# A change to a kernel

A Trainium2 kernel in Tile for eight cores. Each change is traced through the code before it is run; then its result is given, and at the end why.

## The inputs

From the reference program:

~~~python
D_MODEL = 1024
BATCH = 1
SEQ = 256
DEPTH = 2
PLE_DIM = 256
MIX_WIDTH = D_MODEL
RET_HEAD_DIM = 128
RET_HEADS = (MIX_WIDTH // 2) // RET_HEAD_DIM
RET_WIDTH = RET_HEADS * RET_HEAD_DIM
MOBA_HEAD_DIM = 128
MOBA_HEADS = (MIX_WIDTH - RET_WIDTH) // MOBA_HEAD_DIM
MOBA_WIDTH = MOBA_HEADS * MOBA_HEAD_DIM
SPLIT_SIZES = [RET_WIDTH] * 4 + [MOBA_WIDTH] * 4
IN_WIDTH = sum(SPLIT_SIZES)
RET_CHUNK = 128
MOBA_BLOCK = 256
MOBA_TOPK = 3
MOBA_Q_CHUNK = 64
N_BUCKETS = 32
MAX_DISTANCE = 2048
ROPE_THETA = 10000.0
EPS = 1e-6
NEG_INF = -1e30
kernel_name = "hymba_retention_moba_hybrid"
_drawn_inputs = setup_float32
def setup_float32(seed: int = 0) -> dict:
    key = jax.random.key(0)
    ks = jax.random.split(key, 12)
    f = jnp.float32
    nrm = jax.random.normal
    return {
        "x": nrm(ks[0], (BATCH, SEQ, D_MODEL), f),
        "p": nrm(ks[1], (DEPTH, BATCH, SEQ, PLE_DIM), f),
        "norm_g": 1.0 + 0.02 * nrm(ks[2], (DEPTH, D_MODEL), f),
        "w_in": nrm(ks[3], (DEPTH, D_MODEL, IN_WIDTH), f) * D_MODEL ** -0.5,
        "ret_norm_g": 1.0 + 0.02 * nrm(ks[4], (DEPTH, RET_WIDTH), f),
        "q_norm_g": 1.0 + 0.02 * nrm(ks[5], (DEPTH, MOBA_HEAD_DIM), f),
        "k_norm_g": 1.0 + 0.02 * nrm(ks[6], (DEPTH, MOBA_HEAD_DIM), f),
        "rel_bias": 0.5 * nrm(ks[7], (N_BUCKETS, MOBA_HEADS), f),
        "w_out": nrm(ks[8], (DEPTH, MIX_WIDTH, D_MODEL), f) * MIX_WIDTH ** -0.5,
        "w_ple": nrm(ks[9], (DEPTH, PLE_DIM, D_MODEL), f) * PLE_DIM ** -0.5,
        "ple_norm_g": 1.0 + 0.02 * nrm(ks[10], (DEPTH, D_MODEL), f),
        "w_ple_gate": nrm(ks[11], (DEPTH, D_MODEL, D_MODEL), f) * D_MODEL ** -0.5,
    }
def setup_float32(seed=0):
    import zlib
    import numpy as np
    out = dict(_drawn_inputs(seed))
    spreads = {}
    factors = {'ret_norm_g': 5.927,
     'q_norm_g': 8.0,
     'k_norm_g': 8.0,
     'ple_norm_g': 4.621,
     'rel_bias': 5.015}
    for name, (base, spread) in spreads.items():
        noise = np.random.default_rng([zlib.crc32(name.encode()), seed]).standard_normal(out[name].shape)
        drawn = base * np.exp(spread * noise) if base else spread * noise
        out[name] = __import__('jax').numpy.asarray(drawn.astype(out[name].dtype))
    for name, factor in factors.items():
        out[name] = (out[name] * factor).astype(out[name].dtype)
    return out
def setup_inputs():
    return {k: jnp.asarray(v).astype(jnp.bfloat16) for k, v in setup_float32(0).items()}
~~~

## The kernel

This version passes the check below. Parts that the changes do not touch are left out, as marked.

~~~python
import contextlib
import math
import ml_dtypes
import numpy as np
import concourse.bass as bass
from concourse import mybir
BF = mybir.dt.bfloat16
F32 = mybir.dt.float32
I32 = mybir.dt.int32
AF = mybir.ActivationFunctionType
OP = mybir.AluOpType
GROUPS = [list(range(8))]
EPS = 1e-6
S = 256
ALL = ("core_a", "core_b", "hbm")
DM = 1024
def input_shard_spec():
    return {
        "w_in": (None, None, "core_a"),
        "rel_bias": (None, ("core_b", "hbm")),
        "ret_norm_g": (None, ("core_b", "hbm")),
        "w_out": (None, None, ALL),
        "w_ple_gate": (None, None, ALL),
        "w_ple": (None, None, ALL),
        "ple_norm_g": (None, ALL),
    }
NCOL = 24
F_TAB = NCOL + 256 + 256
# ... lines 29 to 31 left out
    half = 64
# ... lines 33 to 70 left out
def bucket_onehot():
    oh = np.zeros((33, 384), np.float32)
    for k in range(384):
        dist = 255 - k
        if dist < 0:
            oh[32, k] = 1.0
        elif dist < 16:
            oh[dist, k] = 1.0
        else:
            v = np.float32(np.log(np.float32(dist) / np.float32(16))) / np.float32(math.log(2048 / 16)) * np.float32(16)
            oh[min(31, 16 + int(v)), k] = 1.0
    return oh
LAT = {
# ... lines 84 to 89 left out
class Plan:
    def __init__(self, nbanks=7):
        self.ops, self.lastw, self.readers = [], {}, {}
        self.nbanks = nbanks
    def add(self, eng, cost, reads, writes, fn, q=0.0, net=False, bias=0.0, gate=False):
        r, w = reads.split(), writes.split()
        if eng == "P":
            cost = 0.03 + cost * 0.62
        preds = set()
        for n in r + w:
            if n in self.lastw:
                preds.add(self.lastw[n])
        for n in w:
            preds.update(self.readers.get(n, ()))
        i = len(self.ops)
        for n in w:
            self.lastw[n] = i
            self.readers[n] = []
        for n in r:
            if n not in w:
                self.readers.setdefault(n, []).append(i)
        self.ops.append(dict(eng=eng, cost=cost, preds=preds, fn=fn, q=q, net=net, bias=bias, gate=gate,
                             banks=[n for n in dict.fromkeys(r + w) if n[0] == "#"]))
    def run(self, banks):
# ... lines 114 to 119 left out
        def tail(o):
            if not o["q"]:
                return o["cost"]
            return o["cost"] + o["q"] + (0.6 if o["net"] else 1.6)
        prio = [0.0] * n
        for i in reversed(range(n)):
            o = ops[i]
            best = 0.0
            for s_ in succ[i]:
                best = max(best, prio[s_] + (0.0 if o["q"] else LAT.get((o["eng"], ops[s_]["eng"]), 0.0)))
            prio[i] = best + tail(o) + o["bias"]
        uses = {}
        for i, o in enumerate(ops):
            for b in o["banks"]:
                uses[b] = uses.get(b, 0) + 1
        free = [(0.0, k) for k in range(self.nbanks)]
        held, lastuse = {}, {}
        npred = [len(o["preds"]) for o in ops]
        ready = [i for i in range(n) if npred[i] == 0]
        done = [0.0] * n
        fin = [0.0] * n
        te, qfree, order = {}, 0.0, []
        start = [0.0] * n
        def est(i):
            o = ops[i]
            t = te.get(o["eng"], T0[o["eng"]])
            for p in o["preds"]:
                if o["gate"] and ops[p]["net"]:
                    t = max(t, start[p] + ops[p]["cost"])
                    continue
                t = max(t, done[p] + (0.0 if ops[p]["q"] else LAT.get((ops[p]["eng"], o["eng"]), 0.0)))
            need = [b for b in o["banks"] if b not in held]
            if need:
                if len(need) > len(free):
                    return None
                t = max(t, sorted(free)[len(need) - 1][0] + 0.1)
            return t
        while ready:
            cand = [(e, i) for e, i in ((est(i), i) for i in ready) if e is not None]
            assert cand, "no PSUM bank free"
            e0, i0 = min(cand, key=lambda c: (c[0], -prio[c[1]]))
# ... lines 161 to 170 left out
            start[i] = e
            if eng == "P" and e < 5.0:
                o["cost"] = (o["cost"] - 0.03) / 0.62
            te[eng] = e + o["cost"]
            if o["q"]:
                qs = max(qfree, te[eng] + (0.45 if o["net"] else 0.65))
                qfree = qs + o["q"]
                done[i] = qfree + (0.15 if o["net"] else 0.96)
            else:
                done[i] = te[eng]
            for b in o["banks"]:
                if uses[b] == 0:
                    free.append((te[eng], held.pop(b)))
# ... lines 184 to 218 left out
def kernel(tc, ins, outs):
# ... lines 220 to 226 left out
    rope_d = nc.inline_tensor(np.ascontiguousarray(tabs[:, :, NCOL + 256:]).reshape(8 * 128, 256), name="core_rope")
# ... lines 228 to 230 left out
    with contextlib.ExitStack() as st:
        cp = st.enter_context(tc.sbuf_pool(name="const", bufs=1))
        ps = st.enter_context(tc.psum_pool(name="ps", bufs=1))
        banks = [ps.tile([128, 512], F32, name=f"bank{k}") for k in range(8)]
        def T(shape, dt, name):
            return cp.tile(shape, dt, name=name)
        x_sb = [T([128, DM], BF, f"x_sb{t}") for t in range(2)]
        wqk = [[T([128, 4, 2, 128], BF, f"wqk{l}{h}") for h in range(2)] for l in range(2)]
        wvz = [[T([128, 4, 2, 128], BF, f"wvz{l}{h}") for h in range(2)] for l in range(2)]
        wo = [T([128, 8, 128], BF, f"wo{l}") for l in range(2)]
        wg = [T([128, 8, 128], BF, f"wg{l}") for l in range(2)]
        wpl = T([128, 2, 2, 128], BF, "wpl")
        tab = T([128, NCOL], F32, "tab")
        mask = T([128, 256], BF, "mask")
        rope = T([128, 256], F32, "rope")
        ident = T([128, 128], BF, "ident")
        identf = T([128, 128], F32, "identf")
        oh = T([33, 384], BF, "oh")
        rb = T([33, 1], BF, "rb")
        vrow = T([16, 128], BF, "vrow")
        rows1 = T([1, 512], BF, "rows1")
# ... lines 252 to 255 left out
        ones = T([128, 128], BF, "ones")
        onesf = T([8, 128], F32, "onesf")
# ... lines 258 to 261 left out
        LT = [(l, t) for l in range(2) for t in range(2)]
        D = {}
        for l, t in LT:
            D["os", l, t] = T([128, 128], BF, f"os{l}{t}")
            D["oA", l, t] = T([128, 8, 128], BF, f"oA{l}{t}")
            D["x1s", l, t] = T([128, 128], BF, f"x1s{l}{t}")
            D["x1A", l, t] = T([128, 8, 128], BF, f"x1A{l}{t}")
            D["r1s", l, t] = T([1, 128], F32, f"r1s{l}{t}")
            D["r1A", l, t] = T([8, 128], F32, f"r1A{l}{t}")
            D["x2s", l, t] = T([128, 128], BF, f"x2s{l}{t}")
            D["x2A", l, t] = T([128, 8, 128], BF, f"x2A{l}{t}")
            if l == 0:
                D["r2s", l, t] = T([1, 128], F32, f"r2s{l}{t}")
                D["r2A", l, t] = T([8, 128], F32, f"r2A{l}{t}")
        for l in range(2):
            D["prs", l, 0] = T([2, 128], F32, f"prs{l}")
            D["prA", l, 0] = T([16, 128], F32, f"prA{l}")
        outs_ = [d[:] for (n, _, _), d in D.items() if n.endswith("A")]
        cc = st.enter_context(tc.collective(replica_groups=GROUPS, shared_outs=outs_, sems=len(outs_)))
        sems = list(cc.sems)
        st.enter_context(tc.manual_schedule())
        L = Plan()
        add = L.add
        def bf(bank, n):
            return bank[:].bitcast(BF)[:, 0:n]
        def gather(name, l, t, rows=False):
            def fn(B):
                o, i = D[name + "A", l, t], D[name + "s", l, t]
                sem = sems.pop(0)
                n = cc.remote_dma_broadcast_einops(
                    o[:], i[:], remote_sem=sem, repeat="R p f -> S (R p) f" if rows else "R p f -> S p R f")
                cc.wait_inc(sem, n, acquire=[o[:]])
            add("G", 0.06, f"{name}s{l}{t}", f"{name}A{l}{t} sent_{name}{l}{t}", fn, q=0.02 if rows else 0.73, net=True)
        def dma(eng, q, reads, writes, o, i, bias=0.0):
            e = {"S": sp, "A": a, "G": g}[eng]
            add(eng, {"S": 0.38, "A": 0.45, "G": 0.44}[eng], reads, writes, lambda B: e.dma_start(out=o, in_=i), q=q, bias=bias)
        reg = {}
        def get_pid(B):
            reg["pid"] = sp.partition_id()
            reg["hoff"] = (reg["pid"] % 4) * 128
        def ddma(q, writes, o, fi, reads=""):
            add("S", 0.46, "pid " + reads, writes, lambda B: sp.dma_start(out=o, in_=fi()), q=q)
        def load_win(l, dst, nm, j0, h, j):
            src = w_in[l].rearrange("(k q) (j c) -> q k j c", q=128, j=4)
            ddma(0.73, f"{nm}{l}{h}{j}", dst[l][h][:, :, j, :],
                 lambda: src[:, 4 * h:4 * h + 4, j0 + j, bass.ds(reg["hoff"], 128)])
        def load_sq(name, dst, nm, l, h):
            src = ins[name][l].rearrange("(k q) c -> q k c", q=128)
            dma("S", 0.73, "", f"{nm}{l}{h}", dst[l][:, 4 * h:4 * h + 4, :], src[:, 4 * h:4 * h + 4, :])
        def flat(ap):
            return ap.rearrange("l c -> (l c)").unsqueeze(0)
        fillw = T([128, 512], BF, "fillw")
        v.memset(fillw[:], 0.0)
        add("V", 0.05, "", "rb1", lambda B: v.memset(rb[32:33, :], -1e30))
        add("V", 0.14, "", "ones", lambda B: v.memset(ones[:], 1.0))
        add("V", 0.14, "", "onesf", lambda B: v.memset(onesf[:], 1.0))
        add("V", 0.05, "", "warm", lambda B: v.memset(warm[:], 0.0))
        add("G", 0.05, "", "mhalf", lambda B: g.memset(mhalf[:], -0.5))
        dma("A", 0.18, "", "ident", ident[:], id_d[:, :], bias=300.0)
        dma("A", 0.03, "", "vrow", vrow[:], ins["norm_g"][:, :].rearrange("l (k c) -> (l k) c", c=128), bias=250.0)
        dma("A", 0.76, "", "x1", x_sb[1][:], x[0, 128:256, :], bias=200.0)
        add("A", 1.4, "warm", "warm", lambda B: a.activation(warm[:], warm[:], AF.Exp), bias=150.0)
        dma("S", 0.76, "", "x0", x_sb[0][:], x[0, 0:128, :], bias=300.0)
        add("S", 0.95, "", "pid", get_pid, bias=200.0)
        for h in range(2):
            for j in range(2):
                load_win(0, wqk, "wqk", 0, h, j)
        ddma(0.07, "tab", tab[:], lambda: tabs_d[bass.ds(reg["pid"] * 128, 128), :])
        ddma(0.364, "rope", rope[:], lambda: rope_d[bass.ds(reg["pid"] * 128, 128), :])
        dma("G", 0.02, "", "rb0", rb[0:32, :], ins["rel_bias"][:, :], bias=150.0)
        dma("G", 0.07, "", "oh", oh[:], oh_d[:, :], bias=150.0)
        dma("G", 0.01, "", "rows1a", rows1[:].rearrange("o (l h c) -> o l h c", l=2, h=2)[:, :, 0, :], ins["q_norm_g"][:, :].unsqueeze(0), bias=140.0)
        dma("G", 0.01, "", "rows1b", rows1[:].rearrange("o (l h c) -> o l h c", l=2, h=2)[:, :, 1, :], ins["k_norm_g"][:, :].unsqueeze(0), bias=140.0)
        dma("S", 0.01, "", "rows2a", rows2[0:1, 0:256], flat(ins["ret_norm_g"][:, :]))
        dma("S", 0.01, "", "rows2b", rows2[0:1, 256:512], flat(ins["ple_norm_g"][:, :]))
        for h in range(2):
            for j in range(2):
                load_win(0, wvz, "wvz", 2, h, j)
        ddma(0.18, "mask", mask[:], lambda: mask_d[bass.ds(reg["pid"] * 128, 128), :])
        ddma(0.01, "grow", grow[:], lambda: ins["norm_g"][1:2, bass.ds(reg["pid"] * 128, 128)])
        for h in range(2):
            load_sq("w_out", wo, "wo", 0, h)
        ddma(0.364, "xo", xo[:], lambda: x[0].rearrange("(t q) d -> q t d", t=2)[:, :, bass.ds(reg["pid"] * 128, 128)])
        dma("S", 0.18, "", "identf", identf[:], idf_d[:, :])
        for l in range(2):
            dma("S", 0.38, "", f"p{l}", p_sb[:, l], p[l, 0].rearrange("(t q) d -> q t d", t=2))
# ... lines 348 to 352 left out
        add("V", 0.08, "#gT", "gT", lambda B: v.tensor_copy(gT[:], bf(B["#gT"], 16)))
# ... lines 354 to 356 left out
        def emit_xt(t):
            for hf in range(2):
                nm = f"#xt{t}{hf}"
                def tr(B, hf=hf, nm=nm):
                    for k in range(4):
                        c = (4 * hf + k) * 128
                        pe.transpose(bf(B[nm], 512)[:, k * 128:(k + 1) * 128], x_sb[t][:, c:c + 128], ident[:])
                def ev(B, hf=hf, nm=nm):
                    v.tensor_tensor(
                        xT[t][:, 4 * hf:4 * hf + 4, :], bf(B[nm], 512).rearrange("q (k c) -> q k c", k=4),
                        gT[:, 4 * hf:4 * hf + 4].unsqueeze(2).to_broadcast([128, 4, 128]), OP.mult)
# ... lines 368 to 375 left out
        add("V", 0.46, "#bps", "bsb", lambda B: v.tensor_copy(bsb[:], B["#bps"][0:1, 0:384]))
        row = bsb[:]
        skew = bass.AP(tensor=row.tensor, offset=row.offset + 127, ap=[list(row.ap[0]), [-1, 128], [1, 256]])
        dma("S", 0.364, "bsb", "tb", tb[:], skew, bias=20.0)
        Ce = [[T([128, 2, 128], F32, f"ce{l}{t}") for t in range(2)] for l in range(2)]
        gqk1 = T([128, 256], F32, "gqk1")
        add("P", 0.43, "rows1a rows1b ones", "#grp", lambda B: pe.matmul(B["#grp"][:], ones[0:1, :], rows1[:], start=True, stop=True))
        def cs(t, i):
            o = t * 128 + i * 64
            return rope[:, o:o + 64]
        def cosb(t):
            return cs(t, 0).unsqueeze(1).to_broadcast([128, 4, 64])
        def grows(B, l):
            return B["#grp"][:, 256 * l:256 * l + 256]
        for t in range(2):
            add("V", 0.4, "#grp tab rope", f"ce0{t}", lambda B, t=t: v.scalar_tensor_tensor(
                Ce[0][t][:].rearrange("q h (a c) -> q (h a) c", a=2), grows(B, 0).rearrange("q (b c) -> q b c", b=4), f_c,
                cosb(t), OP.mult, OP.add))
        add("A", 0.36, "#grp tab", "gqk1", lambda B: a.activation(gqk1[:], grows(B, 1), AF.Copy, scale=f_c))
        def emit_ce1(t):
            add("G", 0.75, "gqk1 rope", f"ce1{t}", lambda B: g.tensor_tensor(
                Ce[1][t][:].rearrange("q h (a c) -> q (h a) c", a=2), gqk1[:].rearrange("q (b c) -> q b c", b=4), cosb(t), OP.add))
        Gn = T([128, 2, 128], F32, "Gn")
# ... lines 399 to 403 left out
        add("V", 0.45, "#grp2 tab", "Gn", lambda B: v.tensor_scalar(
            Gn[:].rearrange("q l c -> q (l c)"), B["#grp2"][:, 0:256], tab[:, 12:13], tab[:, 7:8], OP.mult, OP.add))
        add("A", 0.27, "#grp2", "plb", lambda B: a.copy(plb[:].rearrange("q l c -> q (l c)"), B["#grp2"][:, 256:512]))
        add("P", 0.06, "grow ident", "#gown", lambda B: pe.transpose(bf(B["#gown"], 1), grow[:], ident[0:1, 0:1]))
        add("V", 0.07, "#gown", "gown", lambda B: v.tensor_copy(gown[:], bf(B["#gown"], 1)))
# ... lines 409 to 412 left out
        rpl = T([128, 4], F32, "rpl")
        def ple(l, go):
            for t in range(2):
                nm, pp = f"#pt{l}{t}", f"#pp{l}{t}"
                def tr(B, t=t, nm=nm):
                    for k in range(2):
                        pe.transpose(bf(B[nm], 256)[:, k * 128:(k + 1) * 128], p_sb[:, l, t, k * 128:(k + 1) * 128], ident[:])
                def mm(B, t=t, pp=pp):
                    for k in range(2):
                        pe.matmul(B[pp][:, 0:128], pT[:, l, k, t * 128:(t + 1) * 128], wpl[:, l, k, :], start=(k == 0), stop=(k == 1))
                add("P", 0.21, f"p{l} ident {go}", nm, tr)
                add("A", 0.26, nm, f"pT{l}{t}", lambda B, t=t, nm=nm: a.copy(
                    pT[:, l, :, t * 128:(t + 1) * 128], bf(B[nm], 256).rearrange("q (k c) -> q k c", k=2)))
                add("P", 0.21, f"pT{l}{t} wpl{l}", pp, mm)
                add("A", 0.26, pp, f"pss{l}{t}", lambda B, t=t, pp=pp: a.activation(
                    jp[:], B[pp][:, 0:128], AF.Square, accum_out=pss[:, 2 * l + t:2 * l + t + 1]))
                add("V", 0.2, f"{pp} plb", f"e05{l}{t}", lambda B, t=t, pp=pp: v.tensor_tensor(
                    e05[l][t][:], B[pp][:, 0:128], plb[:, l, :], OP.mult))
            prn, rtn = f"#prp{l}", f"#rt{l}"
            add("P", 0.1, f"pss{l}0 pss{l}1 identf", prn, lambda B: pe.transpose(B[prn][0:2, 0:128], pss[:, 2 * l:2 * l + 2], identf[:]))
            add("V", 0.2, prn, f"prs{l}0", lambda B: v.tensor_copy(D["prs", l, 0][:], B[prn][0:2, 0:128]))
            gather("pr", l, 0, rows=True)
            add("P", 0.06, f"prA{l}0 tab", rtn, lambda B: pe.matmul(B[rtn][:, 0:2], D["prA", l, 0][:], tab[0:16, 16:18], start=True, stop=True))
            add("V", 0.07, rtn, f"wr{l}", lambda B: v.tensor_scalar(wr[:, 2 * l:2 * l + 2], B[rtn][:, 0:2], 4.0 / DM, 4.0 * EPS, OP.mult, OP.add))
            add("G", 0.66, f"wr{l} mhalf", f"rpl{l}", lambda B: g.tensor_tensor(
                rpl[:, 2 * l:2 * l + 2], wr[:, 2 * l:2 * l + 2], mhalf[:, 0:2], OP.pow))
            for t in range(2):
                c = 2 * l + t
                add("V", 0.2, f"rpl{l}", f"e05{l}{t}", lambda B, t=t, c=c: v.tensor_scalar(
                    e05[l][t][:], e05[l][t][:], rpl[:, c:c + 1], None, OP.mult))
        qkT = [T([128, 2, 256], BF, f"qkT{l}") for l in range(2)]
        vb = {(l, t): T([128, 128], BF, f"vb{l}{t}") for l, t in LT}
        def attention(l, t):
            s_ = f"{l}{t}"
            def TT(shape, dt, name):
                return T(shape, dt, name + s_)
            src = xT[t] if l == 0 else D["x2A", 0, t]
            def srcn(h):
                return f"xT{t}{h}" if l == 0 else f"x2A0{t}"
            qpn, vzn = "#qp" + s_, "#vz" + s_
            def proj(h, wt, nm):
                def fn(B):
                    for k in range(4 * h, 4 * h + 4):
                        pe.matmul(B[nm][:, 0:256], src[:, k, :], wt[l][h][:, k % 4].rearrange("q j c -> q (j c)"),
                                  start=(k == 0), stop=(k == 7))
                return fn
            for h in range(2):
                add("P", 0.85, f"{srcn(h)} wqk{l}{h}0 wqk{l}{h}1", qpn, proj(h, wqk, qpn))
            w, r, wB = TT([128, 1], F32, "w"), TT([128, 1], F32, "r"), TT([128, 2], F32, "wB")
            if l == 0:
                ssn = f"ssx{t}"
            else:
                ssn = "#sst" + s_
                add("P", 0.06, f"r2A0{t} onesf", ssn, lambda B: pe.matmul(
                    B[ssn][:, 0:1], D["r2A", 0, t][:], onesf[:, 0:1], start=True, stop=True))
            def wfn(B):
                ss = ssx[:, t:t + 1] if l == 0 else B[ssn][:, 0:1]
                v.tensor_scalar(w[:], ss, 4.0 / DM, 4.0 * EPS, OP.mult, OP.add)
            add("V", 0.07, ssn, "w" + s_, wfn)
            add("V", 0.13, f"w{s_} tab", "wB" + s_, lambda B: v.tensor_scalar(wB[:], tab[:, 2 * t:2 * t + 2], w[:], None, OP.mult))
            add("G", 0.505, f"w{s_} mhalf", "r" + s_, lambda B: g.tensor_tensor(r[:], w[:], mhalf[:, 0:1], OP.pow))
            ssqk, jk, sqk = TT([128, 2], F32, "ssqk"), TT([128, 128], BF, "jk"), TT([128, 2], F32, "sqk")
            for h in range(2):
                add("A", 0.26, qpn, f"ssqk{s_}{h}", lambda B, h=h: a.activation(
                    jk[:], B[qpn][:, h * 128:(h + 1) * 128], AF.Square, accum_out=ssqk[:, h:h + 1]))
            add("V", 0.13, f"ssqk{s_}0 ssqk{s_}1 wB{s_} tab", f"arg{s_}", lambda B: v.scalar_tensor_tensor(
                ssqk[:], ssqk[:], tab[:, 6:7], wB[:], OP.mult, OP.add))
            add("G", 0.66, f"arg{s_} mhalf", f"sqk{s_}0 sqk{s_}1", lambda B: g.tensor_tensor(sqk[:], ssqk[:], mhalf[:, 0:2], OP.pow))
            ra, rbt = TT([128, 256], F32, "ra"), TT([128, 2, 2, 64], F32, "rbt")
            sn = cs(t, 1).unsqueeze(1).to_broadcast([128, 2, 64])
            def qv(B):
                return B[qpn][:, 0:256].rearrange("p (a h c) -> p a h c", a=2, h=2)
            add("V", 0.335, f"{qpn} ce{s_}", "ra" + s_, lambda B: v.tensor_tensor(
                ra[:], B[qpn][:, 0:256], Ce[l][t][:].rearrange("q h c -> q (h c)"), OP.mult))
            add("V", 0.2, f"{qpn} rope", f"rbt{s_}0", lambda B: v.scalar_tensor_tensor(
                rbt[:, :, 0, :], qv(B)[:, :, 1, :], -1.0, sn, OP.mult, OP.mult))
            add("V", 0.2, f"{qpn} rope", f"rbt{s_}1", lambda B: v.tensor_tensor(rbt[:, :, 1, :], qv(B)[:, :, 0, :], sn, OP.mult))
            qkr, junk = TT([128, 256], BF, "qkr"), TT([128, 2], F32, "junk")
            tpn = "#tqk" + s_
            for h in range(2):
                add("V", 0.27, f"ra{s_} rbt{s_}0 rbt{s_}1 sqk{s_}{h}", f"qkr{s_}{h}", lambda B, h=h: v.tensor_tensor_reduce(
                    qkr[:, h * 128:(h + 1) * 128], ra[:, h * 128:(h + 1) * 128],
                    rbt[:, h].rearrange("p a c -> p (a c)"), sqk[:, h:h + 1], 0.0, OP.add, OP.add, junk[:, h:h + 1]))
                add("P", 0.1, f"qkr{s_}{h} ident", tpn, lambda B, h=h: pe.transpose(
                    bf(B[tpn], 256)[:, h * 128:(h + 1) * 128], qkr[:, h * 128:(h + 1) * 128], ident[:]))
            kq = qkT[l]
            add("A", 0.26, tpn, "kq" + s_, lambda B: a.copy(
# ... lines 500 to 506 left out
            add("V", 0.13 + 0.135 * (t + 1), f"{sn_} tb tab", "ns" + s_, lambda B: v.tensor_tensor_reduce(
                ns[:, 0:n], B[sn_][:, 0:n], tb[:, 256 - n:256], -1.0, tab[:, 13:14], OP.add, OP.min, nmx[:]))
            def rmm(B):
                for kb in range(t + 1):
                    pe.matmul(B[rn][:, kb * 128:(kb + 1) * 128], kq[:, 1, kb * 128:(kb + 1) * 128],
                              kq[:, 0, t * 128:(t + 1) * 128], start=True, stop=True)
            add("P", 0.11 * (t + 1), kqs, rn, rmm)
            RT, E, rs = TT([128, 256], BF, "RT"), TT([128, 256], BF, "E"), TT([128, 1], F32, "rs")
            add("A", 0.28 + 0.107 * (t + 1), "ns" + s_, f"E{s_} rs{s_}", lambda B: a.activation(
                E[:, 0:n], ns[:, 0:n], AF.Exp, scale=-1.0, bias=nmx[:], accum_out=rs[:]))
            add("V", 0.065 + 0.135 * (t + 1), f"{rn} mask", "RT" + s_, lambda B: v.tensor_tensor(
                RT[:, 0:n], B[rn][:, 0:n], mask[:, 256 - n:256], OP.mult))
            for h in range(2):
                add("P", 0.85, f"{srcn(h)} wvz{l}{h}0 wvz{l}{h}1", vzn, proj(h, wvz, vzn))
            vs, sv, nm, th = TT([128, 128], F32, "vs"), TT([128, 1], F32, "sv"), TT([128, 1], F32, "nm"), TT([128, 128], F32, "th")
            zr, zg = TT([128, 128], F32, "zr"), TT([128, 128], F32, "zg")
            add("A", 0.35, f"{vzn} r{s_}", "vs" + s_, lambda B: a.activation(vs[:], B[vzn][:, 0:128], AF.Copy, scale=r[:], accum_out=sv[:]))
            add("V", 0.13, f"vs{s_} tab", "nm" + s_, lambda B: v.tensor_scalar(nm[:], sv[:], tab[:, 10:11], None, OP.mult))
            add("A", 0.34, f"{vzn} r{s_} nm{s_}", "vb" + s_, lambda B: a.activation(vb[l, t][:], B[vzn][:, 0:128], AF.Identity, scale=r[:], bias=nm[:]))
            add("A", 0.25, f"{vzn} r{s_}", "th" + s_, lambda B: a.activation(th[:], B[vzn][:, 128:256], AF.Tanh, scale=r[:]))
            add("V", 0.263, f"{vzn} r{s_} Gn", "zr" + s_, lambda B: v.scalar_tensor_tensor(
                zr[:], B[vzn][:, 128:256], r[:], Gn[:, l, :], OP.mult, OP.mult))
            add("V", 0.2, f"th{s_} zr{s_}", "zg" + s_, lambda B: v.scalar_tensor_tensor(zg[:], th[:], 1.0, zr[:], OP.add, OP.mult))
            ten, opn = "#te" + s_, "#op" + s_
            def tre(B):
                for kb in range(t + 1):
                    pe.transpose(bf(B[ten], 256)[:, kb * 128:(kb + 1) * 128], E[:, kb * 128:(kb + 1) * 128], ident[:])
            add("P", 0.11 * (t + 1), f"E{s_} ident", ten, tre)
            ET, t1b = TT([128, 256], BF, "ET"), TT([128, 1], F32, "t1b")
            add("A", 0.14 + 0.107 * (t + 1), f"{ten} tab", "ET" + s_, lambda B: a.activation(ET[:, 0:n], bf(B[ten], 256)[:, 0:n], AF.Copy))
            def t1fn(B):
                v.tensor_scalar(t1b[:], rs[:], rs[:], tab[:, 9:10], OP.mult, OP.add)
            add("V", 0.19, f"rs{s_} tab", "t1b" + s_, t1fn)
            def omm1(B):
                for kb in range(t + 1):
                    pe.matmul(B[opn][:, 0:128], RT[:, kb * 128:(kb + 1) * 128], vb[l, kb][:], start=(kb == 0), stop=False)
            def omm2(B):
                for kb in range(t + 1):
                    pe.matmul(B[opn][:, 0:128], ET[:, kb * 128:(kb + 1) * 128], vb[l, kb][:], start=False, stop=(kb == t))
# ... lines 546 to 550 left out
            add("V", 0.13, f"so{s_} t1b{s_} tab", "ao" + s_, lambda B: v.scalar_tensor_tensor(so_[:], so_[:], tab[:, 8:9], t1b[:], OP.mult, OP.add))
            add("G", 0.5, f"ao{s_} mhalf", "sc" + s_, lambda B: g.tensor_tensor(sc[:], so_[:], mhalf[:, 0:1], OP.pow))
            add("V", 0.263, f"{opn} sc{s_} zg{s_}", "o" + s_, lambda B: v.scalar_tensor_tensor(o[:], B[opn][:, 0:128], sc[:], zg[:], OP.mult, OP.mult))
            ton = "#to" + s_
            add("P", 0.107, f"o{s_} ident", ton, lambda B: pe.transpose(bf(B[ton], 128), o[:], ident[:]))
            add("V", 0.13, ton, "os" + s_, lambda B: v.tensor_copy(D["os", l, t][:], bf(B[ton], 128)))
            gather("o", l, t)
        def tail(l, t):
            s_ = f"{l}{t}"
            def TT(shape, dt, name):
                return T(shape, dt, name + s_)
            oA, xA = D["oA", l, t], D["x1A", l, t]
            xpn, y2n, gpn, r1n = "#xp" + s_, "#y2" + s_, "#gp" + s_, "#r1" + s_
            def chain(nm, lhs, rhs, start, last=True):
                def half(h):
                    def fn(B):
                        for k in range(4 * h, 4 * h + 4):
                            pe.matmul(B[nm][:, 0:128], lhs(k), rhs(k), start=(start and k == 0), stop=(k == 7 and last))
                    return fn
                return half
            yc = chain(xpn, lambda k: wo[l][:, k, :], lambda k: oA[:, k, :], False)
            xqn = "#xq" + s_
            yc2 = chain(xqn, lambda k: wo[l][:, k, :], lambda k: oA[:, k, :], False, last=False)
            y2c = chain(y2n, lambda k: oA[:, k, :], lambda k: wo[l][:, k, :], False)
            gc = chain(gpn, lambda k: xA[:, k, :], lambda k: wg[l][:, k, :], True)
            if l == 0:
                add("P", 0.107, "xo ident", xpn, lambda B: pe.matmul(B[xpn][:, 0:128], xo[:, t, :], ident[:], start=True, stop=False))
            else:
                add("P", 0.43, f"xres{t} identf", xpn, lambda B: pe.matmul(B[xpn][:, 0:128], identf[:], xres[t][:], start=True, stop=False))
                add("P", 0.43, f"xres{t} identf", y2n, lambda B: pe.matmul(B[y2n][:, 0:128], xres[t][:], identf[:], start=True, stop=False))
            for h in range(2):
                add("P", 0.43, f"oA{s_} wo{l}{h}", xpn, yc(h))
            add("V", 0.2, xpn, "x1s" + s_, lambda B: v.tensor_copy(D["x1s", l, t][:], B[xpn][:, 0:128]))
            gather("x1", l, t)
            sq = TT([128, 128], BF, "sq")
            add("A", 0.17, xpn, "sq" + s_, lambda B: a.activation(sq[:], B[xpn][:, 0:128], AF.Square))
            add("P", 0.107, f"sq{s_} ones", f"{r1n} go{s_}", lambda B: pe.matmul(B[r1n][0:1, 0:128], ones[:, 0:1], sq[:], start=True, stop=True))
            add("V", 0.2, r1n, "r1s" + s_, lambda B: v.tensor_copy(D["r1s", l, t][:], B[r1n][0:1, 0:128]))
            gather("r1", l, t, rows=True)
            if l:
                for h in range(2):
                    add("P", 0.43, f"oA{s_} wo{l}{h} go{s_}", y2n, y2c(h))
            else:
                add("P", 0.107, f"xo ident go{s_}", xqn, lambda B: pe.matmul(B[xqn][:, 0:128], xo[:, t, :], ident[:], start=True, stop=False))
                for h in range(2):
                    add("P", 0.43, f"oA{s_} wo{l}{h}", xqn, yc2(h))
            for h in range(2):
                add("P", 0.43, f"x1A{s_} wg{l}{h}", gpn, gc(h))
            w1, r1, tg = TT([128, 1], F32, "w1"), TT([128, 1], F32, "r1"), TT([128, 128], F32, "tg")
            rbn = "#rb" + s_
            add("P", 0.06, f"r1A{s_} onesf", rbn, lambda B: pe.matmul(B[rbn][:, 0:1], D["r1A", l, t][:], onesf[:, 0:1], start=True, stop=True))
            add("V", 0.07, rbn, "w1" + s_, lambda B: v.tensor_scalar(w1[:], B[rbn][:, 0:1], 4.0 / DM, 4.0 * EPS, OP.mult, OP.add))
            add("G", 0.505, f"w1{s_} mhalf", "r1" + s_, lambda B: g.tensor_tensor(r1[:], w1[:], mhalf[:, 0:1], OP.pow))
            add("A", 0.25, f"{gpn} r1{s_}", "tg" + s_, lambda B: a.activation(tg[:], B[gpn][:, 0:128], AF.Tanh, scale=r1[:]))
            x2s = D["x2s", l, t]
            u = TT([128, 128], BF if l == 0 else F32, "u")
            add("V", 0.2, f"tg{s_} e05{s_}", "u" + s_, lambda B: v.scalar_tensor_tensor(u[:], tg[:], 1.0, e05[l][t][:], OP.add, OP.mult))
            if l == 0:
                add("P", 0.107, f"u{s_} ident", xqn, lambda B: pe.matmul(B[xqn][:, 0:128], u[:], ident[:], start=False, stop=True))
                add("V", 0.26, f"{xqn} gown", "x2s" + s_, lambda B: v.tensor_scalar(x2s[:], B[xqn][:, 0:128], gown[:], None, OP.mult))
# ... lines 611 to 613 left out
                add("A", 0.17, xqn, "sq2" + s_, lambda B: a.activation(sq2[:], B[xqn][:, 0:128], AF.Square))
                add("P", 0.107, f"sq2{s_} ones", r2n, lambda B: pe.matmul(B[r2n][0:1, 0:128], ones[:, 0:1], sq2[:], start=True, stop=True))
                add("V", 0.2, r2n, "r2s" + s_, lambda B: v.tensor_copy(D["r2s", l, t][:], B[r2n][0:1, 0:128]))
                gather("r2", l, t, rows=True)
                add("A", 0.17, xqn, f"xres{t}", lambda B: a.copy(xres[t][:], B[xqn][:, 0:128]))
            else:
                add("V", 0.2, f"u{s_} {y2n}", "x2s" + s_, lambda B: v.tensor_tensor(x2s[:], u[:], B[y2n][:, 0:128], OP.add))
                gather("x2", l, t)
                dma("S", 0.76, "x2A" + s_, "out" + s_, out[0, t * 128:(t + 1) * 128, :], D["x2A", l, t][:].rearrange("q r f -> q (r f)"))
        attention(0, 0)
        attention(0, 1)
        ple(0, "")
        tail(0, 0)
        tail(0, 1)
        o_sent, r_sent, x_sent = "sent_o00 sent_o01", "sent_r100 sent_r101", "sent_x200 sent_x201"
        HJ = [(h, j) for h in range(2) for j in range(2)]
        def gated(after, dst, nm, load):
            add("G", 0.06, after, nm, lambda B: g.memset(dst, 0.0), gate=True, bias=50.0)
            load()
        for h, j in HJ:
            load_win(1, wqk, "wqk", 0, h, j)
        for n_, (h, j) in enumerate(HJ):
            gated(o_sent if n_ == 0 else r_sent, wvz[1][h][0:1, 0, j, 0:1], f"wvz1{h}{j}", lambda: load_win(1, wvz, "wvz", 2, h, j))
        for nm, name, dst in (("wo", "w_out", wo), ("wg", "w_ple_gate", wg)):
# ... lines 638 to 650 left out
~~~

## The check

Each version is built for the chip and then run in the instruction-level simulator with its race detector on. The run must end, and the outputs must be finite and agree with the reference within bounds. A version can fail by a data race, a semaphore race, a deadlock, NaN or inf, wrong values, a read of memory that it has not written, or a refusal by the build. The simulator fills memory that was never written with NaN and refuses most reads of bytes that still belong to an earlier tile. Tile gives a tile its slot at its first write; tiles of one tag take their slots in the order in which the code first writes them, while other ready work may be reordered; a deadlock over slots is found when the kernel is built. The race detector takes semaphore waits and drains, with what follows from them, as order. Queue order serves between TensorE's matmuls and transposes, except in the row-tile case below; on another engine it does not order a compute instruction's write after an earlier compute instruction's read, whatever the distance. It also counts as data races, when nothing orders them, two engines on one PSUM bank and 32-partition quadrant, reads included; two matmuls from different row tiles of one tiling mode into one bank and quadrant; and two Pool instructions in which different Q7 cores both read or both write the same 16 partitions, the cores being counted from each operand's start partition. A wait on an engine's compute instruction covers its earlier compute instructions. Most reads of SBUF or PSUM bytes last written under another tensor's name are refused, padding included.

## Change 1, to the kernel above

~~~diff
--- before.py
+++ after.py
@@ -134,6 +134,7 @@
                 uses[b] = uses.get(b, 0) + 1
         free = [(0.0, k) for k in range(self.nbanks)]
         held, lastuse = {}, {}
+        turn = {}
         npred = [len(o["preds"]) for o in ops]
         ready = [i for i in range(n) if npred[i] == 0]
         done = [0.0] * n
@@ -148,6 +149,10 @@
                     t = max(t, start[p] + ops[p]["cost"])
                     continue
                 t = max(t, done[p] + (0.0 if ops[p]["q"] else LAT.get((ops[p]["eng"], o["eng"]), 0.0)))
+            for b in o["banks"]:
+                for e2, t2 in turn.get(b, {}).items():
+                    if e2 != o["eng"] and o["eng"] != "P":
+                        t = max(t, t2 + LAT.get((e2, o["eng"]), 0.0))
             need = [b for b in o["banks"] if b not in held]
             if need:
                 if len(need) > len(free):
@@ -172,6 +177,9 @@
             if eng == "P" and e < 5.0:
                 o["cost"] = (o["cost"] - 0.03) / 0.62
             te[eng] = e + o["cost"]
+            if eng != "P":
+                for b in o["banks"]:
+                    turn.setdefault(b, {})[eng] = te[eng]
             if o["q"]:
                 qs = max(qfree, te[eng] + (0.45 if o["net"] else 0.65))
                 qfree = qs + o["q"]
@@ -242,7 +250,8 @@
         wpl = T([128, 2, 2, 128], BF, "wpl")
         tab = T([128, NCOL], F32, "tab")
         mask = T([128, 256], BF, "mask")
-        rope = T([128, 256], F32, "rope")
+        rope = T([128, 384], F32, "rope")
+        one8 = T([128, 8], F32, "one8")
         ident = T([128, 128], BF, "ident")
         identf = T([128, 128], F32, "identf")
         oh = T([33, 384], BF, "oh")
@@ -264,10 +273,8 @@
         for l, t in LT:
             D["os", l, t] = T([128, 128], BF, f"os{l}{t}")
             D["oA", l, t] = T([128, 8, 128], BF, f"oA{l}{t}")
-            D["x1s", l, t] = T([128, 128], BF, f"x1s{l}{t}")
-            D["x1A", l, t] = T([128, 8, 128], BF, f"x1A{l}{t}")
-            D["r1s", l, t] = T([1, 128], F32, f"r1s{l}{t}")
-            D["r1A", l, t] = T([8, 128], F32, f"r1A{l}{t}")
+            D["x1s", l, t] = T([128, 130], BF, f"x1s{l}{t}")
+            D["x1A", l, t] = T([128, 8, 130], BF, f"x1A{l}{t}")
             D["x2s", l, t] = T([128, 128], BF, f"x2s{l}{t}")
             D["x2A", l, t] = T([128, 8, 128], BF, f"x2A{l}{t}")
             if l == 0:
@@ -277,21 +284,25 @@
             D["prs", l, 0] = T([2, 128], F32, f"prs{l}")
             D["prA", l, 0] = T([16, 128], F32, f"prA{l}")
         outs_ = [d[:] for (n, _, _), d in D.items() if n.endswith("A")]
-        cc = st.enter_context(tc.collective(replica_groups=GROUPS, shared_outs=outs_, sems=len(outs_)))
+        cc = st.enter_context(tc.collective(replica_groups=GROUPS, shared_outs=outs_, sems=len(outs_) + 1))
         sems = list(cc.sems)
         st.enter_context(tc.manual_schedule())
         L = Plan()
         add = L.add
         def bf(bank, n):
             return bank[:].bitcast(BF)[:, 0:n]
-        def gather(name, l, t, rows=False):
+        def gather(name, l, t, rows=False, more="", half=None):
+            lo, hi, hn = (0, 128, "") if half is None else (64 * half, 64 * half + 64, "ab"[half])
             def fn(B):
                 o, i = D[name + "A", l, t], D[name + "s", l, t]
+                if half is not None:
+                    o, i = o[lo:hi], i[lo:hi]
                 sem = sems.pop(0)
                 n = cc.remote_dma_broadcast_einops(
                     o[:], i[:], remote_sem=sem, repeat="R p f -> S (R p) f" if rows else "R p f -> S p R f")
                 cc.wait_inc(sem, n, acquire=[o[:]])
-            add("G", 0.06, f"{name}s{l}{t}", f"{name}A{l}{t} sent_{name}{l}{t}", fn, q=0.02 if rows else 0.73, net=True)
+            add("G", 0.06, f"{name}s{l}{t} {more}", f"{name}A{l}{t}{hn} sent_{name}{l}{t}{hn}", fn,
+                q=0.02 if rows else 0.73 * (hi - lo) / 128, net=True)
         def dma(eng, q, reads, writes, o, i, bias=0.0):
             e = {"S": sp, "A": a, "G": g}[eng]
             add(eng, {"S": 0.38, "A": 0.45, "G": 0.44}[eng], reads, writes, lambda B: e.dma_start(out=o, in_=i), q=q, bias=bias)
@@ -316,6 +327,7 @@
         add("V", 0.14, "", "ones", lambda B: v.memset(ones[:], 1.0))
         add("V", 0.14, "", "onesf", lambda B: v.memset(onesf[:], 1.0))
         add("V", 0.05, "", "warm", lambda B: v.memset(warm[:], 0.0))
+        add("V", 0.07, "", "one8", lambda B: v.memset(one8[:], 1.0))
         add("G", 0.05, "", "mhalf", lambda B: g.memset(mhalf[:], -0.5))
         dma("A", 0.18, "", "ident", ident[:], id_d[:, :], bias=300.0)
         dma("A", 0.03, "", "vrow", vrow[:], ins["norm_g"][:, :].rearrange("l (k c) -> (l k) c", c=128), bias=250.0)
@@ -323,19 +335,19 @@
         add("A", 1.4, "warm", "warm", lambda B: a.activation(warm[:], warm[:], AF.Exp), bias=150.0)
         dma("S", 0.76, "", "x0", x_sb[0][:], x[0, 0:128, :], bias=300.0)
         add("S", 0.95, "", "pid", get_pid, bias=200.0)
-        for h in range(2):
-            for j in range(2):
+        for j in range(2):
+            for h in range(2):
                 load_win(0, wqk, "wqk", 0, h, j)
         ddma(0.07, "tab", tab[:], lambda: tabs_d[bass.ds(reg["pid"] * 128, 128), :])
-        ddma(0.364, "rope", rope[:], lambda: rope_d[bass.ds(reg["pid"] * 128, 128), :])
+        ddma(0.364, "rope", rope[:, 0:256], lambda: rope_d[bass.ds(reg["pid"] * 128, 128), :])
         dma("G", 0.02, "", "rb0", rb[0:32, :], ins["rel_bias"][:, :], bias=150.0)
         dma("G", 0.07, "", "oh", oh[:], oh_d[:, :], bias=150.0)
         dma("G", 0.01, "", "rows1a", rows1[:].rearrange("o (l h c) -> o l h c", l=2, h=2)[:, :, 0, :], ins["q_norm_g"][:, :].unsqueeze(0), bias=140.0)
         dma("G", 0.01, "", "rows1b", rows1[:].rearrange("o (l h c) -> o l h c", l=2, h=2)[:, :, 1, :], ins["k_norm_g"][:, :].unsqueeze(0), bias=140.0)
         dma("S", 0.01, "", "rows2a", rows2[0:1, 0:256], flat(ins["ret_norm_g"][:, :]))
         dma("S", 0.01, "", "rows2b", rows2[0:1, 256:512], flat(ins["ple_norm_g"][:, :]))
-        for h in range(2):
-            for j in range(2):
+        for j in range(2):
+            for h in range(2):
                 load_win(0, wvz, "wvz", 2, h, j)
         ddma(0.18, "mask", mask[:], lambda: mask_d[bass.ds(reg["pid"] * 128, 128), :])
         ddma(0.01, "grow", grow[:], lambda: ins["norm_g"][1:2, bass.ds(reg["pid"] * 128, 128)])
@@ -383,6 +395,11 @@
         def cs(t, i):
             o = t * 128 + i * 64
             return rope[:, o:o + 64]
+        add("G", 0.4, "rope", "nsin", lambda B: g.tensor_scalar(
+            rope[:, 256:384].rearrange("q (t c) -> q t c", t=2), rope[:, 0:256].rearrange("q (t a c) -> q t a c", t=2, a=2)[:, :, 1, :],
+            -1.0, None, OP.mult), bias=20.0)
+        def pair(ap, step):
+            return bass.AP(tensor=ap.tensor, offset=ap.offset, ap=[list(ap.ap[0]), [step, 2], [1, 64]])
         def cosb(t):
             return cs(t, 0).unsqueeze(1).to_broadcast([128, 4, 64])
         def grows(B, l):
@@ -449,15 +466,15 @@
             src = xT[t] if l == 0 else D["x2A", 0, t]
             def srcn(h):
                 return f"xT{t}{h}" if l == 0 else f"x2A0{t}"
-            qpn, vzn = "#qp" + s_, "#vz" + s_
-            def proj(h, wt, nm):
+            qkn, vn, zn = ["#q" + s_, "#k" + s_], "#v" + s_, "#z" + s_
+            def proj(h, j, wt, nm):
                 def fn(B):
                     for k in range(4 * h, 4 * h + 4):
-                        pe.matmul(B[nm][:, 0:256], src[:, k, :], wt[l][h][:, k % 4].rearrange("q j c -> q (j c)"),
-                                  start=(k == 0), stop=(k == 7))
+                        pe.matmul(B[nm][:, 0:128], src[:, k, :], wt[l][h][:, k % 4, j, :], start=(k == 0), stop=(k == 7))
                 return fn
-            for h in range(2):
-                add("P", 0.85, f"{srcn(h)} wqk{l}{h}0 wqk{l}{h}1", qpn, proj(h, wqk, qpn))
+            for j in range(2):
+                for h in range(2):
+                    add("P", 0.43, f"{srcn(h)} wqk{l}{h}{j}", qkn[j], proj(h, j, wqk, qkn[j]))
             w, r, wB = TT([128, 1], F32, "w"), TT([128, 1], F32, "r"), TT([128, 2], F32, "wB")
             if l == 0:
                 ssn = f"ssx{t}"
@@ -473,24 +490,21 @@
             add("G", 0.505, f"w{s_} mhalf", "r" + s_, lambda B: g.tensor_tensor(r[:], w[:], mhalf[:, 0:1], OP.pow))
             ssqk, jk, sqk = TT([128, 2], F32, "ssqk"), TT([128, 128], BF, "jk"), TT([128, 2], F32, "sqk")
             for h in range(2):
-                add("A", 0.26, qpn, f"ssqk{s_}{h}", lambda B, h=h: a.activation(
-                    jk[:], B[qpn][:, h * 128:(h + 1) * 128], AF.Square, accum_out=ssqk[:, h:h + 1]))
+                add("A", 0.26, qkn[h], f"ssqk{s_}{h}", lambda B, h=h: a.activation(
+                    jk[:], B[qkn[h]][:, 0:128], AF.Square, accum_out=ssqk[:, h:h + 1]))
             add("V", 0.13, f"ssqk{s_}0 ssqk{s_}1 wB{s_} tab", f"arg{s_}", lambda B: v.scalar_tensor_tensor(
                 ssqk[:], ssqk[:], tab[:, 6:7], wB[:], OP.mult, OP.add))
             add("G", 0.66, f"arg{s_} mhalf", f"sqk{s_}0 sqk{s_}1", lambda B: g.tensor_tensor(sqk[:], ssqk[:], mhalf[:, 0:2], OP.pow))
             ra, rbt = TT([128, 256], F32, "ra"), TT([128, 2, 2, 64], F32, "rbt")
-            sn = cs(t, 1).unsqueeze(1).to_broadcast([128, 2, 64])
-            def qv(B):
-                return B[qpn][:, 0:256].rearrange("p (a h c) -> p a h c", a=2, h=2)
-            add("V", 0.335, f"{qpn} ce{s_}", "ra" + s_, lambda B: v.tensor_tensor(
-                ra[:], B[qpn][:, 0:256], Ce[l][t][:].rearrange("q h c -> q (h c)"), OP.mult))
-            add("V", 0.2, f"{qpn} rope", f"rbt{s_}0", lambda B: v.scalar_tensor_tensor(
-                rbt[:, :, 0, :], qv(B)[:, :, 1, :], -1.0, sn, OP.mult, OP.mult))
-            add("V", 0.2, f"{qpn} rope", f"rbt{s_}1", lambda B: v.tensor_tensor(rbt[:, :, 1, :], qv(B)[:, :, 0, :], sn, OP.mult))
+            for h in range(2):
+                add("V", 0.2, f"{qkn[h]} ce{s_}", f"ra{s_}{h}", lambda B, h=h: v.tensor_tensor(
+                    ra[:, h * 128:(h + 1) * 128], B[qkn[h]][:, 0:128], Ce[l][t][:, h, :], OP.mult))
+                add("V", 0.2, f"{qkn[h]} nsin", f"rbt{s_}{h}", lambda B, h=h: v.tensor_tensor(
+                    rbt[:, h], pair(B[qkn[h]][:, 64:128], -64), pair(rope[:, 256 + 64 * t:320 + 64 * t], 64 * t - 192), OP.mult))
             qkr, junk = TT([128, 256], BF, "qkr"), TT([128, 2], F32, "junk")
             tpn = "#tqk" + s_
             for h in range(2):
-                add("V", 0.27, f"ra{s_} rbt{s_}0 rbt{s_}1 sqk{s_}{h}", f"qkr{s_}{h}", lambda B, h=h: v.tensor_tensor_reduce(
+                add("V", 0.27, f"ra{s_}{h} rbt{s_}{h} sqk{s_}{h}", f"qkr{s_}{h}", lambda B, h=h: v.tensor_tensor_reduce(
                     qkr[:, h * 128:(h + 1) * 128], ra[:, h * 128:(h + 1) * 128],
                     rbt[:, h].rearrange("p a c -> p (a c)"), sqk[:, h:h + 1], 0.0, OP.add, OP.add, junk[:, h:h + 1]))
                 add("P", 0.1, f"qkr{s_}{h} ident", tpn, lambda B, h=h: pe.transpose(
@@ -516,16 +530,17 @@
                 E[:, 0:n], ns[:, 0:n], AF.Exp, scale=-1.0, bias=nmx[:], accum_out=rs[:]))
             add("V", 0.065 + 0.135 * (t + 1), f"{rn} mask", "RT" + s_, lambda B: v.tensor_tensor(
                 RT[:, 0:n], B[rn][:, 0:n], mask[:, 256 - n:256], OP.mult))
-            for h in range(2):
-                add("P", 0.85, f"{srcn(h)} wvz{l}{h}0 wvz{l}{h}1", vzn, proj(h, wvz, vzn))
+            for j, nm in enumerate((vn, zn)):
+                for h in range(2):
+                    add("P", 0.43, f"{srcn(h)} wvz{l}{h}{j}", nm, proj(h, j, wvz, nm))
             vs, sv, nm, th = TT([128, 128], F32, "vs"), TT([128, 1], F32, "sv"), TT([128, 1], F32, "nm"), TT([128, 128], F32, "th")
             zr, zg = TT([128, 128], F32, "zr"), TT([128, 128], F32, "zg")
-            add("A", 0.35, f"{vzn} r{s_}", "vs" + s_, lambda B: a.activation(vs[:], B[vzn][:, 0:128], AF.Copy, scale=r[:], accum_out=sv[:]))
+            add("A", 0.35, f"{vn} r{s_}", "vs" + s_, lambda B: a.activation(vs[:], B[vn][:, 0:128], AF.Copy, scale=r[:], accum_out=sv[:]))
             add("V", 0.13, f"vs{s_} tab", "nm" + s_, lambda B: v.tensor_scalar(nm[:], sv[:], tab[:, 10:11], None, OP.mult))
-            add("A", 0.34, f"{vzn} r{s_} nm{s_}", "vb" + s_, lambda B: a.activation(vb[l, t][:], B[vzn][:, 0:128], AF.Identity, scale=r[:], bias=nm[:]))
-            add("A", 0.25, f"{vzn} r{s_}", "th" + s_, lambda B: a.activation(th[:], B[vzn][:, 128:256], AF.Tanh, scale=r[:]))
-            add("V", 0.263, f"{vzn} r{s_} Gn", "zr" + s_, lambda B: v.scalar_tensor_tensor(
-                zr[:], B[vzn][:, 128:256], r[:], Gn[:, l, :], OP.mult, OP.mult))
+            add("A", 0.34, f"{vn} r{s_} nm{s_}", "vb" + s_, lambda B: a.activation(vb[l, t][:], B[vn][:, 0:128], AF.Identity, scale=r[:], bias=nm[:]))
+            add("A", 0.25, f"{zn} r{s_}", "th" + s_, lambda B: a.activation(th[:], B[zn][:, 0:128], AF.Tanh, scale=r[:]))
+            add("V", 0.263, f"{zn} r{s_} Gn", "zr" + s_, lambda B: v.scalar_tensor_tensor(
+                zr[:], B[zn][:, 0:128], r[:], Gn[:, l, :], OP.mult, OP.mult))
             add("V", 0.2, f"th{s_} zr{s_}", "zg" + s_, lambda B: v.scalar_tensor_tensor(zg[:], th[:], 1.0, zr[:], OP.add, OP.mult))
             ten, opn = "#te" + s_, "#op" + s_
             def tre(B):
@@ -572,7 +587,7 @@
             xqn = "#xq" + s_
             yc2 = chain(xqn, lambda k: wo[l][:, k, :], lambda k: oA[:, k, :], False, last=False)
             y2c = chain(y2n, lambda k: oA[:, k, :], lambda k: wo[l][:, k, :], False)
-            gc = chain(gpn, lambda k: xA[:, k, :], lambda k: wg[l][:, k, :], True)
+            gc = chain(gpn, lambda k: xA[:, k, 0:128], lambda k: wg[l][:, k, :], True)
             if l == 0:
                 add("P", 0.107, "xo ident", xpn, lambda B: pe.matmul(B[xpn][:, 0:128], xo[:, t, :], ident[:], start=True, stop=False))
             else:
@@ -580,13 +595,13 @@
                 add("P", 0.43, f"xres{t} identf", y2n, lambda B: pe.matmul(B[y2n][:, 0:128], xres[t][:], identf[:], start=True, stop=False))
             for h in range(2):
                 add("P", 0.43, f"oA{s_} wo{l}{h}", xpn, yc(h))
-            add("V", 0.2, xpn, "x1s" + s_, lambda B: v.tensor_copy(D["x1s", l, t][:], B[xpn][:, 0:128]))
-            gather("x1", l, t)
+            x1s = D["x1s", l, t]
             sq = TT([128, 128], BF, "sq")
             add("A", 0.17, xpn, "sq" + s_, lambda B: a.activation(sq[:], B[xpn][:, 0:128], AF.Square))
-            add("P", 0.107, f"sq{s_} ones", f"{r1n} go{s_}", lambda B: pe.matmul(B[r1n][0:1, 0:128], ones[:, 0:1], sq[:], start=True, stop=True))
-            add("V", 0.2, r1n, "r1s" + s_, lambda B: v.tensor_copy(D["r1s", l, t][:], B[r1n][0:1, 0:128]))
-            gather("r1", l, t, rows=True)
+            add("V", 0.2, xpn, "x1s" + s_, lambda B: v.tensor_copy(x1s[:, 0:128], B[xpn][:, 0:128]))
+            add("P", 0.107, f"sq{s_} ones", f"{r1n} go{s_}", lambda B: pe.matmul(B[r1n][:, 0:1], sq[:], ones[:, 0:1], start=True, stop=True))
+            add("V", 0.07, r1n, "x1t" + s_, lambda B: v.tensor_copy(x1s[:, 128:130].bitcast(F32), B[r1n][:, 0:1]))
+            gather("x1", l, t, more="x1t" + s_)
             if l:
                 for h in range(2):
                     add("P", 0.43, f"oA{s_} wo{l}{h} go{s_}", y2n, y2c(h))
@@ -597,9 +612,9 @@
             for h in range(2):
                 add("P", 0.43, f"x1A{s_} wg{l}{h}", gpn, gc(h))
             w1, r1, tg = TT([128, 1], F32, "w1"), TT([128, 1], F32, "r1"), TT([128, 128], F32, "tg")
-            rbn = "#rb" + s_
-            add("P", 0.06, f"r1A{s_} onesf", rbn, lambda B: pe.matmul(B[rbn][:, 0:1], D["r1A", l, t][:], onesf[:, 0:1], start=True, stop=True))
-            add("V", 0.07, rbn, "w1" + s_, lambda B: v.tensor_scalar(w1[:], B[rbn][:, 0:1], 4.0 / DM, 4.0 * EPS, OP.mult, OP.add))
+            j8 = TT([128, 8], F32, "j8")
+            add("V", 0.08, f"x1A{s_} one8", "w1" + s_, lambda B: v.tensor_tensor_reduce(
+                j8[:], xA[:, :, 128:130].bitcast(F32).rearrange("q r o -> q (r o)"), one8[:], 4.0 / DM, 4.0 * EPS, OP.mult, OP.add, w1[:]))
             add("G", 0.505, f"w1{s_} mhalf", "r1" + s_, lambda B: g.tensor_tensor(r1[:], w1[:], mhalf[:, 0:1], OP.pow))
             add("A", 0.25, f"{gpn} r1{s_}", "tg" + s_, lambda B: a.activation(tg[:], B[gpn][:, 0:128], AF.Tanh, scale=r1[:]))
             x2s = D["x2s", l, t]
@@ -618,15 +633,18 @@
                 add("A", 0.17, xqn, f"xres{t}", lambda B: a.copy(xres[t][:], B[xqn][:, 0:128]))
             else:
                 add("V", 0.2, f"u{s_} {y2n}", "x2s" + s_, lambda B: v.tensor_tensor(x2s[:], u[:], B[y2n][:, 0:128], OP.add))
-                gather("x2", l, t)
-                dma("S", 0.76, "x2A" + s_, "out" + s_, out[0, t * 128:(t + 1) * 128, :], D["x2A", l, t][:].rearrange("q r f -> q (r f)"))
+                for hf in range(2) if t else (None,):
+                    gather("x2", l, t, half=hf)
+                    lo, hi, hn = (0, 128, "") if hf is None else (64 * hf, 64 * hf + 64, "ab"[hf])
+                    dma("S", 0.76 * (hi - lo) / 128, "x2A" + s_ + hn, "out" + s_ + hn, out[0, t * 128 + lo:t * 128 + hi, :],
+                        D["x2A", l, t][lo:hi].rearrange("q r f -> q (r f)"))
         attention(0, 0)
         attention(0, 1)
         ple(0, "")
         tail(0, 0)
         tail(0, 1)
-        o_sent, r_sent, x_sent = "sent_o00 sent_o01", "sent_r100 sent_r101", "sent_x200 sent_x201"
-        HJ = [(h, j) for h in range(2) for j in range(2)]
+        o_sent, r_sent, x_sent = "sent_o00 sent_o01", "sent_x100 sent_x101", "sent_x200 sent_x201"
+        HJ = [(h, j) for j in range(2) for h in range(2)]
         def gated(after, dst, nm, load):
             add("G", 0.06, after, nm, lambda B: g.memset(dst, 0.0), gate=True, bias=50.0)
             load()
~~~

### Trace

1. Hunks in order.
 - `turn` in `Plan.run`: per-bank, per-engine end times raise `est` for other non-P engines.
 - `rope` grows to [128,384]; new `one8`.
 - `x1s`/`x1A` grow to 130 columns; `r1s`/`r1A` vanish; `sems=len(outs_) + 1`.
 - `gather` gains `more` and `half`.
 - Layer-0 loads go j-first.
 - `nsin` on Pool and `pair` are added.
 - Banks `#qp`, `#vz` become `#q`, `#k`, `#v`, `#z`; the rotary code is rewritten.
 - `tail`: token sums ride in `x1s[:, 128:130]`; `w1` comes from a DVE reduce; the last `x2` gather is split.
 - `r_sent` is renamed; `HJ` is reordered.

2. `turn`. It is filled after `te[eng]` is set and read only in `est`. It moves estimated times, never removes an edge from `preds`. Can it make `est` return None? No, only `len(need) > len(free)` does. Lines 161 to 170 and 184 to 218 are left out, so the emitted order is unseen. On a shared bank, `#q00` is read by A (`ssqk`) and V (`ra`, `rbt`) with no name edge. The accesses are to one `bank{k}` tile, and same-bank pairs of two engines are serialized by Tile's bank-level dependencies, whichever order the plan emits.

3. Semaphores. `outs_` holds oA 4, x1A 4, x2A 4, r2A 2, prA 2: 16, plus 1 gives 17. Calls that pop: o 4, x1 4, x2 three whole and two halves 5, r2 2, pr 2: 17. Each gather call has its own semaphore, so the increments of two gather calls never meet one wait.

4. Half gather. For l=1, t=1: hf=0 takes rows 0:64, hf=1 rows 64:128 of both `x2s11` and `x2A11`. Names written are `x2A11a` and `x2A11b`; the output DMAs read the same names and write `out[0, 128:192]` and `out[0, 192:256]`. Together they cover all rows. `lo`, `hi` are locals of each `gather` call, so the closures do not share them. Layer 0 and t=0 keep `hn=""`, so `x2A00`, `sent_x200` and `sent_x201` still exist for the readers. Partitions come from dim 0 of both slices, the form DMA needs.

5. `r_sent` becomes `sent_x100 sent_x101`, written by `gather("x1", 0, t)`. A name with no writer would silently drop a gate; these have one.

6. `nsin`. Source: `rope[:, 0:256]` viewed (t a c), a=1, giving columns 64..127 and 192..255. Destination: 256..319 and 320..383. The read waits on name `rope`, written by the DMA to `rope[:, 0:256]`; source and destination are disjoint. All operands start at partition 0 in SBUF, so Pool's cores keep their own partitions. Legal, no PSUM operand.

7. `pair`. For PSUM: offset 64, steps [-64,2],[1,64], so columns 64..127 then 0..63. For `rope`, t=0: offset 256, step -192, then 64..127; t=1: offset 320, step 64-192 = -128, then 192..255. So `rbt[:, h]` row 0 is upper half times -sin, row 1 lower half times sin, as the two removed instructions gave. The negative step stays inside the partition row, in bounds; dim 0 is kept from the source. The one PSUM input per DVE instruction respects the Trainium skill's PSUM page, which allows only one such tensor input.

8. Rotary waits. `ra{s_}{h}` and `rbt{s_}{h}` are each written once per h, and `qkr` reads both plus `sqk`. `rbt` needs `nsin`, which itself follows `rope`. The old `f"rbt{s_}0 rbt{s_}1"` joint read is no longer needed, since one instruction now writes all of `rbt[:, h]`.

9. Projections. `proj(h, j, ...)` runs k=0..3 then 4..7 on one bank, `start` at k=0 and `stop` at k=7. The two ops write the same bank name, so h=1 follows h=0. Weight slice `wt[l][h][:, k % 4, j, :]` is [128,128], loaded under `wqk{l}{h}{j}`. q and k, v and z now occupy separate banks, so one `start` does not clear another's bits. `th` and `zr` moved to columns 0:128 of `zn`, matching what is written.

10. Is a bank shortage possible? Two attentions can want eight projection banks against `nbanks=7`, where the printed assert would refuse. `#v` is drained once `r` exists; `#q`/`#k` need `ce`, from `#grp`; `#z` needs `Gn`, from `#grp2`. Those come from small loads that the code adds to the plan ahead of `wvz`. In layer 1 `r` needs a bank for `#sst`; t=0 holds four projection banks at most before t=1's gather arrives. No full stall follows from the printed lines, but `LAT` and part of `run` are left out, so the plan cannot be replayed.

11. Token sums. `xp` holds d on partitions and tokens on columns. `pe.matmul(B[r1n][:, 0:1], sq[:], ones[:, 0:1])` gives `sq.T @ ones`: token p's sum on partition p. `x1s[:, 128:130].bitcast(F32)` is one fp32 at byte 256, row pitch 260, both multiples of 4. In `x1A`, rank r sits at byte 260r + 256: 256, 1296 (r=4), 2076 (r=7), all aligned and inside 2080.

12. Reduce. The kernel's other uses read `(in0 op0 in1)*scale`, accumulated by op1 from the seed. Here that is the sum over eight ranks times 4/DM plus 4*EPS, the old `w1`. `one8` is written by V's memset and named in the reads. `rearrange("q r o -> q (r o)")` merges a size-1 dim, giving 8 elements with step 65.

13. First reads. `x1s` columns 0:128 and 128:130 are both written before `gather(..., more="x1t"...)`, which names both writes. `gc` takes `xA[:, k, 0:128]`, so the sum bits never enter a matmul. The removed `r1A` and `rbn` have no remaining printed reader.

14. fp32 halves travel as bf16 in the gather: a low half with all exponent bits set looks like bf16 NaN, expected in about one value in 256. Does anything compute on it as bf16? Only the DMA moves it, same dtype on both sides, hence a byte copy; the reader is the `bitcast(F32)` view. A finiteness test on raw DMA data cannot be excluded from the printed lines.

15. Space: `rope` adds 512 bytes, the rest is tens of bytes per tile, while `r1s`/`r1A` free 4 KiB; no concern.

16. Weighing. No printed line yields a race, a wrong index or an unmet wait. The riskiest new access is the fp32 sum read through `xA[:, :, 128:130].bitcast(F32)`; `gather("x1", l, t, more="x1t" + s_)` and the read of `x1A{s_}` close it. Remaining doubts are the bank assert and a finiteness test on the packed bits. The forecast is a pass.

Verdict before the run: it passes the check (chance of passing: 72 in 100).

### Result

The version produced NaN or inf.

~~~text
concourse.bass_interp.WorkerFailure: Worker process crashed during simulation: 2 (exit code 1), 6 (exit code 1), 7 (exit code 1), 8 (exit code 1)
Worker 2 raised bass_rust.NonfiniteError: x1s01_151 has 1 nan elements, 0.006009615384615385%
(The other workers' errors are in this exception's `raised`, and on stderr.)
~~~

## Trying a fix

Step 14 already found this. The message names `x1s01`, and 1 of 128 × 130 = 16640 bf16 elements is 0.0060096%: a sum's low half read as bf16 NaN. The repair declares `x1s` and `x1A` as F32, since that keeps each sum whole and exact.

~~~diff
--- before.py
+++ after.py
@@ -274,6 +274,6 @@
             D["os", l, t] = T([128, 128], BF, f"os{l}{t}")
             D["oA", l, t] = T([128, 8, 128], BF, f"oA{l}{t}")
-            D["x1s", l, t] = T([128, 130], BF, f"x1s{l}{t}")
-            D["x1A", l, t] = T([128, 8, 130], BF, f"x1A{l}{t}")
+            D["x1s", l, t] = T([128, 65], F32, f"x1s{l}{t}")
+            D["x1A", l, t] = T([128, 8, 65], F32, f"x1A{l}{t}")
             D["x2s", l, t] = T([128, 128], BF, f"x2s{l}{t}")
             D["x2A", l, t] = T([128, 8, 128], BF, f"x2A{l}{t}")
@@ -588,5 +588,5 @@
             yc2 = chain(xqn, lambda k: wo[l][:, k, :], lambda k: oA[:, k, :], False, last=False)
             y2c = chain(y2n, lambda k: oA[:, k, :], lambda k: wo[l][:, k, :], False)
-            gc = chain(gpn, lambda k: xA[:, k, 0:128], lambda k: wg[l][:, k, :], True)
+            gc = chain(gpn, lambda k: xA[:].bitcast(BF)[:, k, 0:128], lambda k: wg[l][:, k, :], True)
             if l == 0:
                 add("P", 0.107, "xo ident", xpn, lambda B: pe.matmul(B[xpn][:, 0:128], xo[:, t, :], ident[:], start=True, stop=False))
@@ -599,7 +599,7 @@
             sq = TT([128, 128], BF, "sq")
             add("A", 0.17, xpn, "sq" + s_, lambda B: a.activation(sq[:], B[xpn][:, 0:128], AF.Square))
-            add("V", 0.2, xpn, "x1s" + s_, lambda B: v.tensor_copy(x1s[:, 0:128], B[xpn][:, 0:128]))
+            add("V", 0.2, xpn, "x1s" + s_, lambda B: v.tensor_copy(bf(x1s, 128), B[xpn][:, 0:128]))
             add("P", 0.107, f"sq{s_} ones", f"{r1n} go{s_}", lambda B: pe.matmul(B[r1n][:, 0:1], sq[:], ones[:, 0:1], start=True, stop=True))
-            add("V", 0.07, r1n, "x1t" + s_, lambda B: v.tensor_copy(x1s[:, 128:130].bitcast(F32), B[r1n][:, 0:1]))
+            add("V", 0.07, r1n, "x1t" + s_, lambda B: v.tensor_copy(x1s[:, 64:65], B[r1n][:, 0:1]))
             gather("x1", l, t, more="x1t" + s_)
             if l:
@@ -615,5 +615,5 @@
             j8 = TT([128, 8], F32, "j8")
             add("V", 0.08, f"x1A{s_} one8", "w1" + s_, lambda B: v.tensor_tensor_reduce(
-                j8[:], xA[:, :, 128:130].bitcast(F32).rearrange("q r o -> q (r o)"), one8[:], 4.0 / DM, 4.0 * EPS, OP.mult, OP.add, w1[:]))
+                j8[:], xA[:, :, 64:65].rearrange("q r o -> q (r o)"), one8[:], 4.0 / DM, 4.0 * EPS, OP.mult, OP.add, w1[:]))
             add("G", 0.505, f"w1{s_} mhalf", "r1" + s_, lambda B: g.tensor_tensor(r1[:], w1[:], mhalf[:, 0:1], OP.pow))
             add("A", 0.25, f"{gpn} r1{s_}", "tg" + s_, lambda B: a.activation(tg[:], B[gpn][:, 0:128], AF.Tanh, scale=r1[:]))
~~~

The gather moves the same bytes as fp32 words. Column 64 is a real sum, and each other word takes its exponent from a finite bf16 in its upper half, so every word is finite. The matmul still reads only the 128 bf16 values of a rank. Byte counts, semaphores and space stay the same. The new risk is the three-dimensional `bitcast(BF)` of `xA`; a later fault hidden by the crash is the other, and a pass remains likely. Chance of passing: 85 in 100.

The patched version passed the check.

The run confirms that change 1 with `x1s` and `x1A` declared F32 passes the check; it was not run on a chip. The patch only quiets the check: the same bytes travel, `gc` reads the same bf16 values and `w1` the same sums. It adds no order and gives up no part of the change. No other printed tile packs fp32 into bf16. The `turn` hunk and the split `x2` gather were never run alone, so neither is proven by itself.

## Why change 1 failed

The rule is that this simulator tests a gathered tile's elements for NaN in the dtype under which the tile is gathered, whether or not an instruction computes on them; it comes from the share in the message, which fits bf16 elements of the declared shape. A finite fp32 sum has a low half that, read as bf16, is NaN for 254 of 65536 patterns. Before the change the sums travelled in the F32 tiles `r1s` and `r1A`, and `x1s` held only bf16 values.

On a chip nothing objects, only the checker does: the same-dtype DMA copies bytes, `gc` reads columns 0:128 only, and the sum is read back as fp32.

The trace in hindsight. Step 14 found the place and then let it go. It computed "about one value in 256", asked whether anything computes on the bits as bf16, and answered "Only the DMA moves it". It assumed that a finiteness test follows the arithmetic use of a value, then conceded that such a test "cannot be excluded", and step 16 still forecast a pass. Step 16 named the packed sum as the riskiest access and said that the gather's `more=` name and the read of `x1A{s_}` close it; those names settle only the order of the accesses, not how a test of the tile reads the bits. Multiplying the rate by 128 rows, four tiles and eight cores gives about sixteen expected NaN patterns in the `x1s` tiles, if the low halves are spread evenly. The declaration `T([128, 130], BF, ...)` beside `.bitcast(F32)`, with `gather` taking the tile as `i[:]`, showed which dtype a test of the gathered tile would use.

Step 10's worry about banks was not borne out: workers were already simulating when they failed, so the assert in `Plan.run` had not fired, and the patched version leaves the plan as it was. Step 15's "free 4 KiB" holds per partition for the four `r1s`/`r1A` pairs, eight tiles of 512 bytes each, as a tile's bytes are reserved on every partition.

To carry over. When a change packs fp32 values into columns of a tile declared bf16, take the low half's NaN rate (254 of 65536) times the number of values, since this simulator tested such a tile's elements as bf16 even where no instruction computes on them as bf16.
